# A change to a kernel

A Trainium2 kernel in raw Bass. Each change is traced through the code before it is run; then its result is given, and at the end why.

## The inputs

From the reference program:

~~~python
D_MODEL = 1024
BATCH = 1
SEQ = 256
DEPTH = 2
N_A_LAYERS = DEPTH // 2
N_B_LAYERS = DEPTH - N_A_LAYERS
D_FF = 2816
A_HEADS = 8
A_KEY_DIM = 128
A_VAL_DIM = D_MODEL // A_HEADS
A_FORGET_DIM = A_HEADS * A_KEY_DIM
A_VAL_WIDTH = A_HEADS * A_VAL_DIM
A_IN_WIDTH = 2 * A_FORGET_DIM + 2 * A_VAL_WIDTH
A_CHUNK = 64
B_WINDOWS = (128, 512, 2048)
B_DILATIONS = (1, 4, 16)
B_GROUPS = 3
B_HEADS = 16
B_HEAD_DIM = D_MODEL // B_HEADS
B_QKV_WIDTH = B_GROUPS * B_HEADS * B_HEAD_DIM
B_BLOCK = 128
NUM_BUCKETS = 32
MAX_DISTANCE = 2048
EPS = 1e-6
N_A_LAYERS_2 = DEPTH // 2
N_B_LAYERS_2 = DEPTH - N_A_LAYERS_2
HEAD_DIM = 64
SB_HEADS = D_MODEL // HEAD_DIM
SWA_Q_HEADS = D_MODEL // HEAD_DIM
SWA_KV_HEADS = 4
SWA_GROUP = SWA_Q_HEADS // SWA_KV_HEADS
WINDOW = 128
Q_BLOCK = 128
ROPE_THETA = 10000.0
RMS_EPS = 1e-6
FFN_RES_SCALE = 0.5
_drawn_inputs = setup_inputs
def setup_inputs(seed=0):
    out = dict(first_inputs(seed))
    for name, value in second_inputs(seed + 1).items():
        if name != "x":
            out[name + "_2"] = value
    return out
def setup_inputs(seed=0):
    import zlib
    import numpy as np
    out = dict(_drawn_inputs(seed))
    spreads = {}
    factors = {'k_gain': 3.381,
     'b_q_gain': 3.607,
     'ffn1_norm_2': 6.31,
     'mix_norm_2': 4.928,
     'ffn2_norm_2': 7.312,
     'kv_norm_2': 8.0,
     'swa_sinks_2': 166.074,
     'final_norm_2': 23.987}
    for name, (base, spread) in spreads.items():
        noise = np.random.default_rng([zlib.crc32(name.encode()), seed]).standard_normal(out[name].shape)
        drawn = base * np.exp(spread * noise) if base else spread * noise
        out[name] = __import__('jax').numpy.asarray(drawn.astype(out[name].dtype))
    for name, factor in factors.items():
        out[name] = (out[name] * factor).astype(out[name].dtype)
    return out
~~~

## The kernel

This version passes the check below. Parts that the changes do not touch are left out, as marked.

~~~python
import math
from contextlib import ExitStack
import numpy as np
import concourse.bass as bass
from concourse import mybir
ALU = mybir.AluOpType
ACT = mybir.ActivationFunctionType
AX = mybir.AxisListType
F32 = mybir.dt.float32
F32R = mybir.dt.float32r
I32 = mybir.dt.int32
P = 128
T = 256
D = 1024
KC = D // P
FF = 2816
FC = FF // P
FPAIRS = FC // 2
W2 = 2 * P
NPAIR = KC // 2
# ... lines 21 to 25 left out
HEADS = 16
HD = 64
GROUPS = 3
WINDOWS = (128, 512, 2048)
DILATIONS = (1, 4, 16)
# ... lines 31 to 37 stand in the diff
KV_HEADS = 4
# ... lines 39 to 46 left out
def t5_bucket(dist):
    exact = BUCKETS // 2
    large = exact + (np.log(np.maximum(dist, 1) / exact) / np.log(MAX_DISTANCE / exact) * (BUCKETS - exact)).astype(np.int32)
# ... lines 50 to 56 stand in the diff
for _name, _width in CONST_WIDTHS:
# ... lines 58 to 60 left out
def constants():
# ... lines 62 to 78 left out
    for half in range(2):
# ... lines 80 to 89 left out
    half = HD // 2
    inv_freq = np.float32(ROPE_THETA) ** (-np.arange(half, dtype=np.float32) / np.float32(half))
# ... lines 92 to 104 stand in the diff
    ctx = ExitStack()
    def sb(name, shape, dt=F32, stack=ctx):
        return stack.enter_context(nc.sbuf_tensor(name, shape, dt))
    def sem(name):
        return ctx.enter_context(nc.semaphore(name))
# ... lines 110 to 114 left out
    def stage(name, kind, count, per_fill=1):
# ... lines 116 to 136 left out
    rows = 0
# ... lines 138 to 143 left out
    updates = [
        ("input", [("g", NG(0, 0))]),
        ("down0", [("g", NG(0, 1))]),
        ("hgrn_out", [("g", NG(0, 2))]),
        ("down1", [("g", NG(1, 0)), ("k", GAIN["kv_norm"])]),
        ("down2", [("g", NG(1, 1))]),
# ... lines 150 to 158 left out
    updates = [(n, us) for n, us in updates if n == "input" or n in stages]
# ... lines 160 to 172 left out
    shift = sb("shift", [P, 8])
# ... lines 174 to 187 stand in the diff
    spare.close()
# ... lines 189 to 196 left out
    gains = sb("gains", [P, GAIN_ROWS])
# ... lines 198 to 210 left out
    r_col = sb("r_col", [P, P])
    r_diag = sb("r_diag", [P, P])
# ... lines 213 to 221 left out
    flat = lambda t: t.rearrange("p c t -> p (c t)")
    ident, ones = const("ident"), const("ones")
    region = ExitStack()
# ... lines 225 to 236 left out
    swa_mask = sb("swa_mask", [P, T], F32, region)
    region.close()
    init = ExitStack()
    x_in = sb("x_in", [P, T // P, D], F32, init)
# ... lines 241 to 247 stand in the diff
    OUT_TURNED = (0, 1, 2, 7)
    BANK_LAST = 3
# ... lines 250 to 258 left out
    evac_done = sem("evac_done")
# ... lines 260 to 271 left out
    bias_in, bias_masked, bias_made, bias_copied, bias_stored = [sem(n) for n in ("bias_in", "bias_masked", "bias_made", "bias_copied", "bias_stored")]
# ... lines 273 to 298 left out
    o_ready = sem("o_ready")
# ... lines 300 to 315 left out
    def bank_of(fill):
# ... lines 317 to 322 stand in the diff
        return hT[:, bass.ds(2 * i, 2), part, :]
    def wide(bank, part):
# ... lines 325 to 327 left out
    operand = {"g": (xg_hi, xg_lo), "k": (xk_hi, xk_lo)}
# ... lines 329 to 331 left out
    before = dict(zip(order[1:], order))
    slot0 = lambda n: (n, n // 2, n % 2, kinds[n])
    FIRST_ROWS = GAIN["kv_norm"]
    LATE_LOADS = len(GAIN) - 1 + 5
    region = ExitStack()
# ... lines 337 to 367 left out
    HG_SLOTS = HG_QFI + HG_UNITS
    HG_TICKS = HG_SLOTS + NPAIR
    HG_SCORES = 3
    HG_OUT = 2
# ... lines 372 to 378 stand in the diff
    HG_PAIRED = 6
# ... lines 380 to 401 left out
        return ap.rearrange("p (n b) -> p n b", b=2 * b)[:, :, b * second:b * second + b]
# ... lines 403 to 416 stand in the diff
    dl_rcp = sb("dl_rcp", [P, 2, 2], F32, region)
    dl_oT = [sb(f"dl_oT{n}", [P, KC, T], F32R, region) for n in range(2)]
# ... lines 419 to 425 left out
    dl_bias_in0, dl_bias_in1 = [sem(n) for n in ("dl_bias_in0", "dl_bias_in1")]
    dl_scored, dl_biased, dl_neg, dl_exp, dl_rd, dl_sc0, dl_sc1 = [
        sem(n) for n in ("dl_scored", "dl_biased", "dl_neg", "dl_exp", "dl_rd", "dl_sc0", "dl_sc1")]
    dl_turned, dl_PTd, dl_pv, dl_ohi = [sem(n) for n in ("dl_turned", "dl_PTd", "dl_pv", "dl_ohi")]
    DL_UNIT = 3 * GROUPS
    DL_UNITS = HEADS // 4
    DL_SLOTS = DL_UNIT * DL_UNITS
# ... lines 433 to 441 stand in the diff
    def dl_projected(point):
        if point == 2 * DL_SLOTS - 1:
# ... lines 444 to 447 left out
    def dl_slot(t):
        return t // DL_UNIT, t % DL_UNIT, t % DL_UNIT >= 2 * GROUPS
# ... lines 450 to 467 stand in the diff
    sk_v = sb("sk_v", [P, 2, T // P, 4 * HD], F32, region)
# ... lines 469 to 487 left out
    SK_BANK, SK_OUT = 2, 6
# ... lines 489 to 505 left out
    region = ExitStack()
# ... lines 507 to 513 left out
        sb(n, [P, 2, 2, 4], F32, region) for n in ("sw_max", "sw_nmax", "sw_sum", "sw_sink", "sw_den", "sw_rcp")]
# ... lines 515 to 524 left out
        c, odd = divmod(a, 2)
        return ps[:, SW_BANK + odd, T * c:T * (c + 1)] if tile else ps[:, SW_BANK + 2, P * a:P * (a + 1)]
    def sw_biased(u, a, tile):
        S = sw_S[:, u % 2, :]
# ... lines 529 to 536 left out
    block = ctx.enter_context(nc.Block())
# ... lines 538 to 560 left out
        def twos(name, col, skip=0, count=None):
# ... lines 562 to 612 left out
    def _(pe):
        pe.sem_inc(slot_done, 2)
        pe.sem_inc(first_half_done, 2)
        def products(n, n2, par, kind, hi, lo, fill, bank, wait_x=None, mid=None):
# ... lines 617 to 636 left out
        def value_products(n, n2, par, kind, hi, lo, fill, bank, mid=None):
# ... lines 638 to 655 left out
        def wide_products(n, n2, par, kind, moving, fill, bank, waits, first=True, last=True, chunk0=0, mid=None):
# ... lines 657 to 730 left out
        def hgrn():
# ... lines 732 to 735 left out
            def late(t):
# ... lines 737 to 756 left out
                for hd in hg_heads(t, 3):
# ... lines 758 to 763 left out
                    for half in range(2):
# ... lines 765 to 778 left out
                        E = hg_E[:, hd % HG_DEEP, LEVELS - 2, P * half:P * (half + 1)]
# ... lines 780 to 783 left out
            for t in range(HG_TICKS):
# ... lines 785 to 804 left out
                if t in HG_BIAS_AT:
                    g = HG_BIAS_AT.index(t)
                    if g:
# ... lines 808 to 815 stand in the diff
                slot = dl_projected(point)
                if slot is not None and not dl_slot(slot)[2]:
# ... lines 818 to 825 left out
                for two in dl_due(point, DL_PV):
                    u, c = divmod(two, 2)
                    pe.wait_ge(dl_PTd, 2 * two + 2)
# ... lines 829 to 875 stand in the diff
                    n = st["base"] + t
                    u, j, values = dl_slot(t)
                    hi, lo = operand["k" if values or j % 2 else "g"]
# ... lines 879 to 1076 left out
    def _(act):
        own = CONST_AT["blk64"][0]
        act.dma_start(cst[:, 0:own], io["consts"][:, 0:own]).then_inc(const_in, 16)
        rows = lambda name, n: bass.AP(io[name].tensor, 0, [[P, n], [1, P]])
        act.dma_start(rows_in[0:FIRST_ROWS, :], rows("norm_gain", FIRST_ROWS)).then_inc(rows_arrived, 16)
        nc.scalar.preload_act_table_set("natural_log_exp_and_others")
        def split_high(n, n2, par, kind, halves=(0, 1)):
# ... lines 1084 to 1086 left out
            for half in halves:
# ... lines 1088 to 1090 left out
                nc.scalar.activation(whi[:, par, off:off + size], raw[:, 2 * par + half, :size], ACT.Copy).then_inc(hi_done, 1)
        def high_x(e, m, fill):
# ... lines 1093 to 1099 stand in the diff
                act.wait_ge(ss_ready, e)
            nc.scalar.activation(squares_of[m][:, :], xpair(m), ACT.Square).then_inc(sq_done if m else acc_done, 1)
            for c in range(2 * m, 2 * m + 2) if e == LAST else ():
                col = GAIN["final_norm_2"] + c
                nc.scalar.activation(fin[:, c, :], x[:, c, :], ACT.Copy, scale=gains[:, col:col + 1]).then_inc(final_y, 1)
        def norm(e, cols=T):
# ... lines 1106 to 1151 left out
        def hgrn():
# ... lines 1153 to 1172 left out
            def late(t):
# ... lines 1174 to 1180 left out
                for u in hg_split(t):
                    act.wait_ge(hg_og, u + 1)
                    nc.scalar.activation(hg_oT[0][:, 2 * u:2 * u + 2, :], hg_out[:, 2 * u:2 * u + 2, :], ACT.Copy).then_inc(hg_ohi, 1)
                for hd in hg_heads(t, 4):
                    act.wait_ge(hg_o, hd + 1)
                    if hd:
# ... lines 1187 to 1207 stand in the diff
                    if t % 3 == 2 and t - 1 < HG_PAIRED:
# ... lines 1209 to 1258 left out
                    if t % 3 == 0:
# ... lines 1260 to 1275 stand in the diff
                    n = dl_qk_number(slot)
                    act.wait_ge(dl_ss, n + 1)
                    if n:
                        act.wait_ge(dl_qkd, n)
                    nc.scalar.activation(dl_rr[:, :], ps[:, BANK_SUM, :], ACT.Ln, scale=1.0 / HD, bias=eps[:, :]).then_inc(dl_ln, 1)
                    act.wait_ge(dl_ln, n + 1)
                    nc.scalar.activation(dl_rr[:, :], dl_rr[:, :], ACT.Exp, scale=-0.5).then_inc(dl_rrd, 1)
                for two in dl_due(point, DL_PV):
# ... lines 1284 to 1300 stand in the diff
                        load_bias(hd + 2)
# ... lines 1302 to 1312 left out
            for t in range(DL_TICKS):
                steps(2 * t)
                if t < DL_SLOTS:
                    n = st["base"] + t
                    split_high(n + 2, (n + 2) // 2, n % 2, kinds[n + 2], (0,))
# ... lines 1318 to 1331 stand in the diff
        def stick():
# ... lines 1333 to 1363 left out
                        for tile, name in ((sk_mask, "neg_mask"), (sk_ident, "ident"), (sk_suffix, "neg_suffix"), (sk_ones, "neg_ones")):
# ... lines 1365 to 1417 left out
        for half in range(2):
# ... lines 1419 to 1457 left out
    def _(dve):
        dve.sem_inc(lo_done, 4)
        dve.sem_inc(evac_done, 2)
        def split_low(n, n2, par, kind, halves=(0, 1)):
# ... lines 1462 to 1474 left out
        def low_x(e, m):
            uses = updates[e][1]
            for n, (which, col) in enumerate(uses):
                ready = xg_ready if which == "g" else xk_ready
# ... lines 1479 to 1486 stand in the diff
            if between:
# ... lines 1488 to 1500 left out
        def scaled(out, fill, e, factor=None):
            if factor is None:
                op = nc.vector.tensor_tensor(pair(out), pair(bank_of(fill)), r_of(e), ALU.mult)
# ... lines 1504 to 1515 stand in the diff
            for tt in range(T // P):
                op = nc.vector.tensor_scalar(out[:, tt, :], bank_of(fill)[:, W2 * tt:W2 * (tt + 1)], r_col[:, tt:tt + 1], None, ALU.mult)
            op.then_inc(evac_done, 1)
        def ffn(f):
            st, e = stages[f"up{f}"], reads[f"up{f}"]
            def body(i):
                p = FPAIRS * f + i
                first = isinstance(i, int) and i == 0
# ... lines 1524 to 1566 left out
        def hgrn():
# ... lines 1568 to 1601 left out
            def late(t):
                if t != HG_GATE[-1]:
                    split_outputs(t)
                for hd in hg_heads(t, 5):
                    dve.wait_ge(hg_or, hd + 1)
                    nc.vector.scalar_tensor_tensor(hg_out[:, hd, :], hg_out[:, hd, :], aux[:, HG_NORM:HG_NORM + 1], hg_rms[:, :],
                                                   ALU.mult, ALU.mult).then_inc(hg_on, 1)
                if t == HG_GATE[-1]:
                    split_outputs(t)
# ... lines 1611 to 1617 stand in the diff
                if t < HG_SLOTS:
# ... lines 1619 to 1688 left out
        def dil():
            st, e, ek = stages["dil"], reads["dil"], reads["dil"] - 1
            def steps(point):
                slot = dl_projected(point)
                if slot is not None and not dl_slot(slot)[2]:
                    n, (u, j, _) = dl_qk_number(slot), dl_slot(slot)
                    g = j // 2
                    dve.wait_ge(dl_rrd, n + 1)
                    if j % 2 == 0:
                        if u:
                            dve.wait_ge(dl_scored, 4 * u)
                        op = nc.vector.scalar_tensor_tensor(dl_q[:, g, :], dl_t[:, slot % 2, :], q_gain[:, g:g + 1],
                                                            dl_rr[:, :], ALU.mult, ALU.mult)
                    else:
                        if u > 1:
                            dve.wait_ge(dl_scored, 4 * (u - 1))
                        op = nc.vector.scalar_tensor_tensor(dl_k[:, u % 2, g, :], dl_t[:, slot % 2, :], aux[:, HG_NORM + 1 + g:HG_NORM + 2 + g],
                                                            dl_rr[:, :], ALU.mult, ALU.mult)
                    op.then_inc(dl_qkd, 1)
                for two in dl_due(point, DL_PV):
# ... lines 1709 to 1737 stand in the diff
# ... lines 1738 to 1740 left out
# ... lines 1741 to 1754 stand in the diff
# ... lines 1755 to 1757 left out
                        nc.vector.tensor_tensor(dl_sq_lo[:, :], dl_sq[:, :], dl_sq_hi[:, :].bitcast(F32), ALU.subtract).then_inc(dl_sqlo, 1)
# ... lines 1759 to 1765 stand in the diff
            def late(t):
                for u in sk_scores_at(t):
                    for odd in range(2):
                        own = slice(3 * T * odd, 3 * T * (odd + 1))
# ... lines 1770 to 1912 left out
        norm(LAST, cols=T // P, bank=BANK_LAST)
        dve.wait_ge(final_turned, 1)
        for half in range(2):
# ... lines 1916 to 1918 left out
    def _(pool):
# ... lines 1920 to 1942 left out
        def hgrn():
# ... lines 1944 to 1947 left out
            for t in range(HG_TICKS):
# ... lines 1949 to 1973 left out
                for u in hg_units(t, 0):
# ... lines 1975 to 1977 left out
                    nc.gpsimd.tensor_tensor(out, out, hg_g[:, :], ALU.mult).then_inc(hg_og, 1)
            out_stage("hgrn_out")
# ... lines 1980 to 1989 stand in the diff
        def swa_kv():
            st = stages["swa_kv"]
            pool.wait_ge(evac_done, st["fill"] + 3)
# ... lines 1993 to 2023 left out
INPUTS = [
    "x", "norm_gain", "ffn_w_in", "ffn_w_out", "a_w_in", "a_lb_logits", "a_out_gain", "a_w_out", "kv_norm", "w_kv",
    "k_gain", "b_w_q", "b_q_gain", "b_w_o", "rel_bias", "ffn1_norm_2", "ffn1_w_in_2", "ffn1_w_out_2",
# ... lines 2027 to 2045 stand in the diff
# ... lines 2046 to 2048 left out
~~~

## The check

Each version is built for the chip and then run in the instruction-level simulator with its race detector on. The run must end, and the outputs must be finite and agree with the reference within bounds. A version can fail by a data race, a semaphore race, a deadlock, NaN or inf, wrong values, a read of memory that it has not written, or a refusal by the build. The simulator fills memory that was never written with NaN and refuses most reads of bytes that still belong to an earlier tile. The race detector takes semaphore waits and drains, with what follows from them, as order. Queue order serves between TensorE's matmuls and transposes, except in the row-tile case below; on another engine it does not order a compute instruction's write after an earlier compute instruction's read, whatever the distance. It also counts as data races, when nothing orders them, two engines on one PSUM bank and 32-partition quadrant, reads included; two matmuls from different row tiles of one tiling mode into one bank and quadrant; and two Pool instructions in which different Q7 cores both read or both write the same 16 partitions, the cores being counted from each operand's start partition. A wait on an engine's compute instruction covers its earlier compute instructions. Most reads of SBUF or PSUM bytes last written under another tensor's name are refused, padding included.

## Change 1, to the kernel above

~~~diff
--- before.py
+++ after.py
@@ -31,7 +31,12 @@
 BUCKETS = 32
 MAX_DISTANCE = 2048
 QKV = GROUPS * HEADS * HD
-SWAPPED = 1
+CLASSES = 4
+OF_CLASS = T // CLASSES
+SHIFTS = 2 * CLASSES - 1
+BIAS_AT = ((0, SHIFTS * P), (SHIFTS * P, P), (SHIFTS * P + P, P))
+BIAS_COLS = (SHIFTS + 2) * P
+BIAS_PRODUCTS = (((0, 0, 2 * T),), ((0, 2 * T, SHIFTS * P),), ((1, SHIFTS * P, (SHIFTS + 1) * P), (2, (SHIFTS + 1) * P, BIAS_COLS)))
 A_HEADS = 8
 LEVELS = 8
 HALF_BLOCK = P // 2
@@ -50,7 +55,7 @@
     return np.where(dist < exact, dist, np.minimum(large, BUCKETS - 1)).astype(np.int32)
 CONST_WIDTHS = [
     ("ident", P), ("ones", P), ("blk64", P), ("neg_suffix", P), ("neg_ones", P), ("rot", P), ("dup0", P), ("dup1", P),
-    ("neg_mask", P), ("hg_mask", (LEVELS - 1) * P), ("swa_mask", T), ("cos", T), ("sin", T), ("onehot", GROUPS * 3 * P),
+    ("neg_mask", P), ("hg_mask", (LEVELS - 1) * P), ("swa_mask", T), ("cos", T), ("sin", T), ("onehot", BIAS_COLS),
 ]
 CONST_AT = {}
 _at = 0
@@ -92,13 +97,13 @@
     angle = np.arange(T, dtype=np.float32)[None, :] * inv_freq[i % half][:, None]
     put("cos", np.cos(angle, dtype=np.float32))
     put("sin", np.sin(angle, dtype=np.float32))
-    onehot = np.zeros((BUCKETS + 1, GROUPS, 3 * P), np.float32)
-    dist = T - 1 - np.arange(3 * P)
-    for g, (w, dil) in enumerate(zip(WINDOWS, DILATIONS)):
+    onehot = np.zeros((BUCKETS + 1, BIAS_COLS), np.float32)
+    for (w, dil), (first, cols) in zip(zip(WINDOWS, DILATIONS), BIAS_AT):
+        dist = T - CLASSES - CLASSES * (np.arange(cols) % P) + (CLASSES - 1 - np.arange(cols) // P if dil == 1 else 0)
         valid = (dist >= 0) & (dist <= w) & (dist % dil == 0)
         bucket = t5_bucket(np.maximum(dist, 0))
-        onehot[bucket[valid], g, np.nonzero(valid)[0]] = 1.0
-        onehot[BUCKETS, g] = ~valid
+        onehot[bucket[valid], first + np.nonzero(valid)[0]] = 1.0
+        onehot[BUCKETS, first:first + cols] = ~valid
     put("onehot", onehot)
     return c
 def build_program(nc, io, upto=None):
@@ -174,14 +179,17 @@
     x = sb("x", [P, KC, T])
     xg = sb("xg", [P, KC, 2, T], F32R)
     xg_hi, xg_lo = [xg[:, :, n, :] for n in range(2)]
-    ROW = 3 * P
     REPEAT = P // HEADS
-    BIAS_STORES = 4 * GROUPS
+    NEAR_ROW, FAR_ROW, FAR_STEP = SHIFTS * P, 2 * P, 2 * P + OF_CLASS
+    NEAR_SECOND, FAR_SECOND = OF_CLASS * (NEAR_ROW - 1) + P, OF_CLASS * (FAR_STEP - 1)
+    NEAR_HEAD, FAR_HEAD = NEAR_SECOND + OF_CLASS * NEAR_ROW, P * FAR_STEP
+    FAR_TABLE = HEADS * NEAR_HEAD
+    BIAS_STORES = 4
     spare = ExitStack()
-    bias_rows = sb("bias_rows", [P, GROUPS, ROW], F32, spare)
+    bias_rows = sb("bias_rows", [P, BIAS_COLS], F32, spare)
     rbx = sb("rbx", [BUCKETS + 1, GROUPS * HEADS], F32, spare)
     rbx8 = sb("rbx8", [BUCKETS + 1, GROUPS * P], F32, spare)
-    onehot = sb("onehot", [BUCKETS + 1, GROUPS * ROW], F32, spare)
+    onehot = sb("onehot", [BUCKETS + 1, BIAS_COLS], F32, spare)
     rows_late = sb("rows_late", [P, P], F32, spare)
     aux_in = sb("aux_in", [P, P], F32, spare)
     hg_mask = sb("hg_mask", [P, LEVELS - 1, P], F32, spare)
@@ -241,7 +249,7 @@
     rows_in = sb("rows_in", [P, P], F32, init)
     out_sb = sb("out_sb", [P, T // P, D], F32, init)
     init.close()
-    bias_dram = nc.dram_tensor("bias_by_distance", (GROUPS * HEADS * P * ROW,), F32, kind="Internal").ap()
+    bias_dram = nc.dram_tensor("bias_by_distance", (HEADS * (NEAR_HEAD + FAR_HEAD),), F32, kind="Internal").ap()
     ps = ctx.enter_context(nc.psum_tensor("ps", [P, 8, 2 * T], F32))
     UP_BANKS, DOWN_BANKS = (3, 0), (3, 5)
     X_BANKS = (0, 1, 5, 6)
@@ -317,6 +325,16 @@
         return ps[:, fill % 2, :]
     def pair(ap):
         return ap.rearrange("p (c t) -> p c t", c=2)
+    def by_class(ap):
+        return ap.rearrange("p (c i k) -> p c k i", c=2, k=CLASSES)
+    def classes(ap):
+        return ap.rearrange("p (c k i) -> p c k i", c=2, k=CLASSES)
+    def ordered(ap, e, which):
+        if updates[e][0] != "down1":
+            return ap
+        return ap.rearrange("p (k i) -> p i k", k=CLASSES) if which == "k" else ap.rearrange("p (i k) -> p i k", k=CLASSES)
+    def class_tokens(ap, tile):
+        return ap.rearrange("p (i a r) -> p a r i", a=2, r=2)[:, tile, :, :]
     def r_of(e):
         return r[:, e % 2:e % 2 + 1, :].broadcast_to([P, 2, T])
     def hidden(i, part):
@@ -372,7 +390,7 @@
     HG_VBANK = 7
     HG_BIAS_BANK = 6
     HG_BIAS_AT = (8, 10, 12)
-    HG_BIAS = 8
+    HG_STORE_AT = (12, 13, 14)
     HG_NORM = 2 * A_HEADS
     HG_START = (2, 3, 5, 6, 8, 9, 11, 12)
     HG_GATE = tuple(max(HG_QFI + u + 1, HG_START[2 * u + 1] + 5) for u in range(HG_UNITS))
@@ -403,14 +421,16 @@
     hg_all = ps[:, HG_SCORES:HG_SCORES + 3, :].rearrange("p b n -> p (b n)")
     HG_OWN = (LEVELS - 1) * P
     HG_CROSS = HG_OWN + T
+    DL_TILE = T + P
     region = ExitStack()
     dl_t = sb("dl_t", [P, 2, 2 * T], F32, region)
     dl_q = sb("dl_q", [P, GROUPS, 2 * T], F32, region)
     dl_k = sb("dl_k", [P, 2, GROUPS, 2 * T], F32, region)
-    dl_v = sb("dl_v", [P, 2, GROUPS, T // P, 4 * HD], F32, region)
-    dl_bias = sb("dl_bias", [P, 2, GROUPS, T], F32, region)
-    dl_S = sb("dl_S", [P, 2, 3 * GROUPS * P], F32, region)
-    dl_PT = sb("dl_PT", [P, 2, 3 * GROUPS * P], F32, region)
+    dl_v = sb("dl_v", [P, 2, T // P, 4 * HD], F32, region)
+    dl_w = sb("dl_w", [P, 2, CLASSES, 4 * HD], F32, region)
+    dl_bias = sb("dl_bias", [P, 2, 2 * DL_TILE], F32, region)
+    dl_S = sb("dl_S", [P, 2, 2 * DL_TILE], F32, region)
+    dl_PT = sb("dl_PT", [P, 2, 2 * DL_TILE], F32, region)
     dl_max = sb("dl_max", [P, 2, 2], F32, region)
     dl_nmax = sb("dl_nmax", [P, 2, 2], F32, region)
     dl_sum = sb("dl_sum", [P, 2, 2], F32, region)
@@ -433,9 +453,9 @@
     DL_TICKS = DL_SLOTS + NPAIR
     DL_BANK = 3
     DL_OUT = 7
-    DL_SCORES = (13, 14, 16, 18)
-    DL_SCALE = (14, 15, 17, 19)
-    DL_TURN = (15, 17, 19, 21)
+    DL_SCORES = (13, 17)
+    DL_SCALE = (14, 18)
+    DL_TURN = (16, 20)
     DL_PV = (19, 22)
     def dl_due(point, steps):
         return [len(steps) * u + a for u in range(DL_UNITS) for a, at_half in enumerate(steps) if point == 2 * DL_UNIT * u + at_half]
@@ -450,18 +470,30 @@
     def dl_qk_number(t):
         u, j, _ = dl_slot(t)
         return 2 * GROUPS * u + min(j, 2 * GROUPS)
-    def dl_blocks(ap, keys):
-        at0 = 0 if keys == T else GROUPS * T
-        return ap[:, at0:at0 + GROUPS * keys].rearrange("p (g k) -> p g k", g=GROUPS)
-    dl_ps = ps[:, DL_BANK:DL_BANK + 3, :].rearrange("p b n -> p (b n)")[:, 0:3 * GROUPS * P]
-    def dl_paired(hd):
-        return hd < HEADS - 2
-    def dl_scores(hd, keys):
-        at0, bank = 0 if keys == T else T, DL_BANK + (hd % 2 and dl_paired(hd))
-        return ps[:, bank:bank + GROUPS, at0:at0 + keys]
-    def dl_rows(a, g):
-        odd = (a + (g == SWAPPED)) % 2
-        return slice(HD * odd, HD * (odd + 1))
+    def dl_heads(point, steps):
+        return [hd for two in dl_due(point, steps) for hd in (2 * two, 2 * two + 1)]
+    def dl_probs(ap, tile):
+        return ap[:, 0:DL_TILE] if tile else ap[:, DL_TILE:2 * DL_TILE]
+    def dl_near(tile):
+        return 0 if tile else P
+    def dl_far(tile):
+        return T if tile else 0
+    def dl_split(hd, tile):
+        return hd == HEADS - 1 and tile == 0
+    def dl_scores(hd, tile):
+        if dl_split(hd, tile):
+            return ps[:, DL_BANK:DL_BANK + 3, DL_TILE:]
+        return ps[:, DL_BANK + 2 * (hd % 2) + 1 - tile, 0:DL_TILE].rearrange("p (b n) -> p b n", b=3)
+    def dl_packed(hd):
+        return hd >= HEADS - 2
+    def dl_all_of(hd):
+        return hd - hd % 2 + 2 if dl_packed(hd) else hd + 1
+    def dl_turned_out(hd):
+        first = 2 * DL_TILE * (hd % 2) if dl_packed(hd) else 0
+        bank = DL_BANK if dl_packed(hd) else DL_BANK + 2 * (hd % 2)
+        return ps[:, bank:DL_BANK + 4 if first == 0 else DL_BANK + 3, :].rearrange("p b n -> p (b n)")[:, first:first + 2 * DL_TILE]
+    def dl_rows(hd):
+        return slice(HD * (hd % 2), HD * (hd % 2 + 1))
     region = ExitStack()
     sk_q = sb("sk_q", [P, 2, 2 * T], F32, region)
     sk_k = sb("sk_k", [P, 2, 2 * T], F32, region)
@@ -808,8 +840,11 @@
                         pe.wait_ge(bias_copied, g)
                     else:
                         pe.wait_ge(bias_masked, 2)
-                    nc.tensor.matmul(ps[:, HG_BIAS_BANK, 0:ROW], rbx8[:, P * g:P * (g + 1)], onehot[:, ROW * g:ROW * (g + 1)],
-                                     start=True, stop=True).then_inc(bias_made, 1)
+                    for group, first, end in BIAS_PRODUCTS[g]:
+                        at0 = first - BIAS_PRODUCTS[g][0][1]
+                        mm = nc.tensor.matmul(ps[:, HG_BIAS_BANK, at0:at0 + end - first], rbx8[:, P * group:P * (group + 1)], onehot[:, first:end],
+                                              start=True, stop=True)
+                    mm.then_inc(bias_made, 1)
         def dil():
             st, e, ek = stages["dil"], reads["dil"], reads["dil"] - 1
             def steps(point):
@@ -829,47 +864,76 @@
                     pe.wait_ge(evac_done, st["fill"] + DL_UNIT * u + DL_UNIT - 1 + 3)
                     if c == 0 and u:
                         pe.wait_ge(o_ready, 8 + 2 * u)
-                    for g in range(GROUPS):
-                        for tile in range(2):
-                            for odd in range(2):
-                                v = dl_v[:, u % 2, g, tile, HD * (2 * c + odd):HD * (2 * c + odd + 1)]
-                                at0, n = (T * g, T) if tile == 0 else (GROUPS * T + P * g, P)
-                                mm = nc.tensor.matmul(ps[HD * odd:HD * (odd + 1), DL_OUT, T * (c + 1) - n:T * (c + 1)], v,
-                                                      dl_PT[:, odd, at0:at0 + n], start=g == 0 and tile == 0 and c == 0,
-                                                      stop=g == GROUPS - 1 and tile == 1, tile_position=(0, HD * odd), skip_group_check=True)
+                    for tile in range(2):
+                        for odd in range(2):
+                            v = dl_v[:, u % 2, tile, HD * (2 * c + odd):HD * (2 * c + odd + 1)]
+                            nc.tensor.matmul(ps[HD * odd:HD * (odd + 1), DL_OUT, T * c:T * (c + 1)], v, dl_PT[:, odd, T * tile:T * (tile + 1)],
+                                             start=c == 0 and tile == 0, stop=False, tile_position=(0, HD * odd), skip_group_check=True)
+                    for kind in range(CLASSES):
+                        at0 = OF_CLASS * kind
+                        for odd in range(2):
+                            w = dl_w[:, u % 2, kind, HD * (2 * c + odd):HD * (2 * c + odd + 1)]
+                            mm = nc.tensor.matmul(ps[HD * odd:HD * (odd + 1), DL_OUT, T * c + at0:T * c + at0 + OF_CLASS], w,
+                                                  dl_PT[:, odd, 2 * T + at0:2 * T + at0 + OF_CLASS], start=False, stop=kind == CLASSES - 1,
+                                                  tile_position=(0, HD * odd), skip_group_check=True)
                     mm.then_inc(dl_pv, 1)
-                for hd in dl_due(point, DL_TURN):
-                    u = hd // 4
+                for hd in dl_heads(point, DL_TURN):
                     pe.wait_ge(dl_sc0, hd + 1)
                     pe.wait_ge(dl_sc1, hd + 1)
-                    pe.wait_ge(dl_biased, 2 * min(hd + 2, 4 * u + 4))
-                    if hd:
-                        pe.wait_ge(dl_PTd, hd)
-                    S = dl_S[:, hd % 2, :]
-                    for g in range(GROUPS):
-                        for out, own in ((T * g, dl_blocks(S, P)[:, g, :]), (T * g + P, dl_blocks(S, T)[:, g, 0:P]),
-                                         (GROUPS * T + P * g, dl_blocks(S, T)[:, g, P:T])):
-                            tr = nc.tensor.transpose(dl_ps[:, out:out + P], own, ident)
+                    pe.wait_ge(dl_biased, 2 * (hd - hd % 2 + 2))
+                    if hd > 1:
+                        pe.wait_ge(dl_PTd, hd - hd % 2)
+                    out = dl_turned_out(hd)
+                    for tile in range(2):
+                        probs = dl_probs(dl_S[:, hd % 2, :], tile)
+                        for half in range(2):
+                            near = dl_near(tile) + P * half
+                            nc.tensor.transpose(out[:, T * half + P * tile:T * half + P * (tile + 1)], probs[:, near:near + P], ident)
+                        tr = nc.tensor.transpose(out[:, 2 * T + P * tile:2 * T + P * (tile + 1)],
+                                                 probs[:, dl_far(tile):dl_far(tile) + P], ident)
                     tr.then_inc(dl_turned, 1)
-                for hd in dl_due(point, DL_SCORES):
-                    u, a = divmod(hd, 4)
+                for two in dl_due(point, DL_SCORES):
+                    u, c = divmod(two, 2)
                     pe.wait_ge(dl_qkd, 2 * GROUPS * (u + 1))
-                    if hd:
-                        pe.wait_ge(dl_biased, 2 * hd)
-                    if hd > 1 or a > 1:
-                        pe.wait_ge(dl_PTd, hd if a == 0 else hd - 1)
-                    first = T * (a // 2)
-                    own, alone = ((hd, 0), (hd, SWAPPED)), ((hd, 2),)
-                    if dl_paired(hd):
-                        alone = () if a % 2 else ((hd, 2), (hd + 1, 2))
-                    for pairs in (own, alone):
-                        for tile, keys in ((1, T), (0, P)):
-                            for head, g in pairs:
-                                rows = dl_rows(head % 4, g)
-                                mm = nc.tensor.matmul(dl_scores(head, keys)[:, g, :], dl_q[rows, g, first + P * tile:first + P * (tile + 1)],
-                                                      dl_k[rows, u % 2, g, first:first + keys], start=True, stop=True,
-                                                      tile_position=(rows.start, 0))
-                    mm.then_inc(dl_scored, 1)
+                    if two:
+                        pe.wait_ge(dl_PTd, 2 * two)
+                    def near(hd, tile, half=None):
+                        rows, first = dl_rows(hd), T * c
+                        queries = dl_q[rows, 0, first + P * tile:first + P * (tile + 1)]
+                        if half is None:
+                            out, keys = ps[:, DL_BANK + 2 * (hd % 2) + 1 - tile, dl_near(tile):dl_near(tile) + T], dl_k[rows, u % 2, 0, first:first + T]
+                        else:
+                            out, keys = dl_scores(hd, tile)[:, 1 + half, :], dl_k[rows, u % 2, 0, first + P * half:first + P * (half + 1)]
+                        return nc.tensor.matmul(out, queries, keys, start=True, stop=True, tile_position=(rows.start, 0))
+                    def far(hds, tile):
+                        for g in range(1, GROUPS):
+                            for half in range(2):
+                                for hd in hds:
+                                    rows, at0 = dl_rows(hd), T * c + OF_CLASS * (2 * tile + half)
+                                    bank = DL_BANK if dl_split(hd, tile) else DL_BANK + 2 * (hd % 2) + 1 - tile
+                                    cols = (DL_TILE if dl_split(hd, tile) else dl_far(tile)) + OF_CLASS * (g - 1)
+                                    mm = nc.tensor.matmul(ps[HD * half:HD * (half + 1), bank, cols:cols + OF_CLASS],
+                                                          dl_q[rows, g, at0:at0 + OF_CLASS], dl_k[rows, u % 2, g, at0:at0 + OF_CLASS],
+                                                          start=True, stop=True, tile_position=(rows.start, HD * half))
+                        return mm
+                    even, odd = 2 * two, 2 * two + 1
+                    if odd < HEADS - 1:
+                        for tile in (1, 0):
+                            near(even, tile)
+                            near(odd, tile)
+                        far((even, odd), 1)
+                        far((even, odd), 0).then_inc(dl_scored, 2)
+                    else:
+                        near(even, 1)
+                        near(odd, 1)
+                        near(even, 0)
+                        far((odd,), 1)
+                        far((even,), 1)
+                        far((even,), 0).then_inc(dl_scored, 1)
+                        pe.wait_ge(dl_scored, even + 1)
+                        far((odd,), 0)
+                        near(odd, 0, 0)
+                        near(odd, 0, 1).then_inc(dl_scored, 1)
             pe.wait_ge(xk_ready, k_before[ek] + KC)
             for t in range(DL_TICKS):
                 if t < DL_SLOTS:
@@ -1093,7 +1157,7 @@
             act.wait_ge(evac_done, fill + 3)
             for which, col in updates[e][1]:
                 for c in range(2 * m, 2 * m + 2):
-                    nc.scalar.activation(operand[which][0][:, c, :], x[:, c, :], ACT.Copy,
+                    nc.scalar.activation(ordered(operand[which][0][:, c, :], e, which), ordered(x[:, c, :], e, ""), ACT.Copy,
                                          scale=gains[:, col + c:col + c + 1]).then_inc(xhi_done, 1)
             act.wait_ge(acc_done, NPAIR * e)
             if m == 0 and e:
@@ -1187,21 +1251,24 @@
                         act.wait_ge(hg_oss, hd)
                     nc.scalar.activation(hg_osq[:, :], ps[:, HG_OUT, 0:T], ACT.Square).then_inc(hg_os2, 1)
                     nc.scalar.activation(hg_out[:, hd, :], ps[:, HG_OUT, 0:T], ACT.Copy).then_inc(hg_oc, 1)
-            def store_bias(g, quarter):
-                rows = REPEAT // 2
-                act.dma_start(bass.AP(bias_dram.tensor, HEADS * P * ROW * g + rows * ROW * quarter, [[4 * rows * ROW, P], [ROW, rows], [1, ROW]]),
-                              bias_rows[:, g:g + 1, :].broadcast_to([P, rows, ROW])).then_inc(bias_stored, 16)
+            def store_bias(at0, row, first, head, step):
+                act.dma_start(bass.AP(bias_dram.tensor, first, [[head, HEADS], [step, OF_CLASS], [1, row]]),
+                              bias_rows[0:HEADS, at0:at0 + row].unsqueeze(1).broadcast_to([HEADS, OF_CLASS, row])).then_inc(bias_stored, 16)
             at_mask = CONST_AT["hg_mask"][0]
             act.dma_start(hg_mask[:, :, :].rearrange("p l t -> p (l t)"), io["consts"][:, at_mask:at_mask + (LEVELS - 1) * P]).then_inc(hg_mask_in, 16)
             for t in range(HG_TICKS):
                 if t == 1:
                     act.wait_ge(lb_steps, 2)
                     nc.scalar.activation(lbt[:, 0:2, :], lbt[:, 0:2, :], ACT.Exp).then_inc(lb_exp, 1)
-                for nth in range(BIAS_STORES):
-                    if t == min(HG_BIAS + 2 + nth, HG_TICKS - 4 + nth // 3):
-                        if nth % 4 == 0:
-                            act.wait_ge(bias_copied, nth // 4 + 1)
-                        store_bias(nth // 4, nth % 4)
+                if t == HG_STORE_AT[0]:
+                    act.wait_ge(bias_copied, 2)
+                    store_bias(0, NEAR_ROW, 0, NEAR_HEAD, NEAR_ROW)
+                if t == HG_STORE_AT[1]:
+                    store_bias(0, NEAR_ROW, NEAR_SECOND, NEAR_HEAD, NEAR_ROW)
+                if t == HG_STORE_AT[2]:
+                    act.wait_ge(bias_copied, GROUPS)
+                    for half in range(2):
+                        store_bias(NEAR_ROW, FAR_ROW, FAR_TABLE + FAR_SECOND * half, FAR_HEAD, FAR_STEP)
                 if t < HG_SLOTS:
                     u, j = hg_slot(t)
                     n = st["base"] + t
@@ -1260,16 +1327,23 @@
                         decays(t)
                     if t - 1 in HG_BIAS_AT:
                         g = HG_BIAS_AT.index(t - 1)
+                        first, end = BIAS_PRODUCTS[g][0][1], BIAS_PRODUCTS[g][-1][2]
                         act.wait_ge(bias_made, g + 1)
-                        nc.scalar.activation(bias_rows[:, g, :], ps[:, HG_BIAS_BANK, 0:ROW], ACT.Copy).then_inc(bias_copied, 1)
+                        nc.scalar.activation(bias_rows[:, first:end], ps[:, HG_BIAS_BANK, 0:end - first], ACT.Copy).then_inc(bias_copied, 1)
                 else:
                     late(t)
                     out_slot("hgrn_out", t - HG_SLOTS)
         def dil():
             st = stages["dil"]
             def load_bias(hd):
-                src = bass.AP(bias_dram.tensor, hd * P * ROW + P - 1, [[ROW - 1, P], [HEADS * P * ROW, GROUPS], [1, T]])
-                act.dma_start(dl_bias[:, hd % 2, :, :], src).then_inc((dl_bias_in0, dl_bias_in1)[hd % 2], 16)
+                arrived = (dl_bias_in0, dl_bias_in1)[hd % 2]
+                for block in range(2):
+                    near = bass.AP(bias_dram.tensor, hd * NEAR_HEAD + P * (1 + 2 * block) + OF_CLASS - 1,
+                                   [[NEAR_ROW - 1, P], [P, CLASSES], [1, OF_CLASS]])
+                    act.dma_start(dl_bias[:, hd % 2, DL_TILE * block:DL_TILE * block + T].rearrange("p (k j) -> p k j", k=CLASSES),
+                                  near).then_inc(arrived, 16)
+                far = bass.AP(bias_dram.tensor, FAR_TABLE + hd * FAR_HEAD + OF_CLASS - 1, [[FAR_STEP - 1, P], [P, 2], [1, OF_CLASS]])
+                act.dma_start(dl_bias[:, hd % 2, T:T + P].rearrange("p (g x) -> p g x", g=2), far).then_inc(arrived, 16)
             def steps(point):
                 slot = dl_projected(point)
                 if slot is not None and not dl_slot(slot)[2]:
@@ -1284,17 +1358,17 @@
                     u, c = divmod(two, 2)
                     if c == 1:
                         act.wait_ge(dl_pv, two + 1)
-                        nc.scalar.activation(flat(dl_oT[0][:, 2 * u:2 * u + 2, :]), ps[:, DL_OUT, :], ACT.Copy).then_inc(dl_ohi, 1)
-                for hd in dl_due(point, DL_TURN):
-                    act.wait_ge(dl_turned, hd + 1)
+                        nc.scalar.activation(by_class(flat(dl_oT[0][:, 2 * u:2 * u + 2, :])), classes(ps[:, DL_OUT, :]), ACT.Copy).then_inc(dl_ohi, 1)
+                for hd in dl_heads(point, DL_TURN):
+                    act.wait_ge(dl_turned, dl_all_of(hd))
                     if hd > 1:
                         act.wait_ge(dl_pv, hd // 2)
-                    nc.scalar.activation(dl_PT[:, hd % 2, :], dl_ps, ACT.Copy).then_inc(dl_PTd, 1)
-                for hd in dl_due(point, DL_SCORES):
+                    nc.scalar.activation(dl_PT[:, hd % 2, :], dl_turned_out(hd), ACT.Copy).then_inc(dl_PTd, 1)
+                for hd in dl_heads(point, DL_SCORES):
                     act.wait_ge(dl_neg, hd + 1)
-                    S = dl_S[:, hd % 2, :]
-                    for tile, keys in ((1, T), (0, P)):
-                        ex = nc.scalar.activation(dl_blocks(S, keys), dl_blocks(S, keys), ACT.Exp, bias=dl_nmax[:, hd % 2, tile:tile + 1],
+                    for tile in (1, 0):
+                        probs = dl_probs(dl_S[:, hd % 2, :], tile)
+                        ex = nc.scalar.activation(probs, probs, ACT.Exp, bias=dl_nmax[:, hd % 2, tile:tile + 1],
                                                   accum_out=dl_sum[:, hd % 2, tile:tile + 1])
                     ex.then_inc(dl_exp, 1)
                     if hd + 2 < HEADS:
@@ -1318,14 +1392,10 @@
                     if t == 0:
                         stage_norm("dil")
                         nc.scalar.activation(dl_blk[:, :], const("blk64"), ACT.Copy).then_inc(dl_blkr, 1)
-                    turn_first = dl_slot(t)[1] > 2 * GROUPS
                     if not dl_slot(t)[2]:
                         squared(t)
-                    if turn_first:
-                        steps(2 * t + 1)
                     split_high(n + 2, (n + 2) // 2, n % 2, kinds[n + 2], (1,))
-                    if not turn_first:
-                        steps(2 * t + 1)
+                    steps(2 * t + 1)
                 else:
                     out_slot("dil_out", t - DL_SLOTS)
                     steps(2 * t + 1)
@@ -1479,8 +1549,8 @@
                 for c in range(2):
                     dve.wait_ge(xhi_done, g_before[e] + k_before[e] + 2 * (len(uses) * m + n) + c + 1)
                     hi, lo = [o[:, 2 * m + c, :] for o in operand[which]]
-                    nc.vector.scalar_tensor_tensor(lo, x[:, 2 * m + c, :], gains[:, col + 2 * m + c:col + 2 * m + c + 1],
-                                                   hi.bitcast(F32), ALU.mult, ALU.subtract).then_inc(ready, 1)
+                    nc.vector.scalar_tensor_tensor(ordered(lo, e, which), ordered(x[:, 2 * m + c, :], e, ""), gains[:, col + 2 * m + c:col + 2 * m + c + 1],
+                                                   ordered(hi.bitcast(F32), e, which), ALU.mult, ALU.subtract).then_inc(ready, 1)
         def norm(e, between=None, cols=T, bank=BANK_SUM):
             dve.wait_ge(ss_ready, e + 1)
             nc.vector.tensor_scalar(ms[:, 0:cols], ps[:, bank, 0:cols], 1.0 / D, EPS, ALU.mult, ALU.add).then_inc(ms_ready, 1)
@@ -1504,12 +1574,24 @@
             else:
                 op = nc.vector.scalar_tensor_tensor(pair(out), pair(bank_of(fill)), factor, r_of(e), ALU.mult, ALU.mult)
             op.then_inc(evac_done, 1)
-        def norm_columns(nth, e):
+        def class_values(g, u, fill):
+            for tile in range(2):
+                for half in range(2):
+                    rows, out = slice(HD * half, HD * (half + 1)), slice(HD * (g - 1), HD * g)
+                    op = nc.vector.tensor_scalar(dl_w[out, u % 2, 2 * tile + half, :], bank_of(fill)[rows, W2 * tile:W2 * (tile + 1)],
+                                                 r_col[rows, tile:tile + 1], None, ALU.mult)
+            op.then_inc(evac_done, 1)
+        def scaled_classes(out, source, e):
+            across = r[:, e % 2, :].rearrange("p (i k) -> p k i", k=CLASSES).unsqueeze(1).broadcast_to([P, 2, CLASSES, OF_CLASS])
+            nc.vector.tensor_tensor(classes(out), source, across, ALU.mult).then_inc(evac_done, 1)
+        def norm_columns(nth, e, by_classes=False):
             dve.wait_ge(r_ready, e + 1)
             for tt in range(T // P):
                 if tt or nth:
                     dve.wait_ge(r_col_ready, T // P * nth + tt)
-                nc.vector.tensor_tensor_reduce(r_diag[:, :], r[:, e % 2, P * tt:P * (tt + 1)], ident, 1.0, 0.0, ALU.mult, ALU.max,
+                halves = lambda ap: ap.rearrange("p (r i) -> p r i", r=2)
+                own = class_tokens(r[:, e % 2, :], tt) if by_classes else halves(r[:, e % 2, P * tt:P * (tt + 1)])
+                nc.vector.tensor_tensor_reduce(halves(r_diag[:, :]), own, halves(ident), 1.0, 0.0, ALU.mult, ALU.max,
                                                r_col[:, tt:tt + 1]).then_inc(r_col_ready, 1)
             dve.wait_ge(r_col_ready, T // P * (nth + 1))
         def scaled_values(out, fill):
@@ -1611,7 +1693,8 @@
             nc.vector.memset(rbx[BUCKETS:BUCKETS + 1, :], NEG).then_inc(bias_masked, 1)
             dve.wait_ge(bias_in, 32)
             dve.wait_ge(bias_masked, 1)
-            nc.vector.tensor_copy(rbx8[:, :].rearrange("p (n k) -> p n k", k=REPEAT), rbx[:, :].unsqueeze(2).broadcast_to([BUCKETS + 1, GROUPS * HEADS, REPEAT])).then_inc(bias_masked, 1)
+            nc.vector.tensor_copy(rbx8[:, :].rearrange("p (g k h) -> p g k h", g=GROUPS, k=REPEAT),
+                                  rbx[:, :].rearrange("p (g h) -> p g h", g=GROUPS).unsqueeze(2).broadcast_to([BUCKETS + 1, GROUPS, REPEAT, HEADS])).then_inc(bias_masked, 1)
             stage_norm("hgrn", lambda: split_low(*ahead_of(st, 0, 0), (0,)))
             norm_columns(0, e)
             for t in range(HG_TICKS):
@@ -1709,29 +1792,30 @@
                     u, c = divmod(two, 2)
                     if c == 1:
                         dve.wait_ge(dl_ohi, u + 1)
-                        nc.vector.tensor_tensor(flat(dl_oT[1][:, 2 * u:2 * u + 2, :]), ps[:, DL_OUT, :],
-                                                flat(dl_oT[0][:, 2 * u:2 * u + 2, :]).bitcast(F32), ALU.subtract).then_inc(o_ready, 2)
-                for hd in dl_due(point, DL_SCALE):
+                        nc.vector.tensor_tensor(by_class(flat(dl_oT[1][:, 2 * u:2 * u + 2, :])), classes(ps[:, DL_OUT, :]),
+                                                by_class(flat(dl_oT[0][:, 2 * u:2 * u + 2, :]).bitcast(F32)), ALU.subtract).then_inc(o_ready, 2)
+                for hd in dl_heads(point, DL_SCALE):
                     dve.wait_ge(dl_exp, hd + 1)
                     nc.vector.reciprocal(dl_rcp[:, hd % 2, :], dl_sum[:, hd % 2, :]).then_inc(dl_rd, 1)
                     dve.wait_ge(dl_rd, hd + 1)
-                    own = dl_S[:, hd % 2, 0:GROUPS * T]
+                    own = dl_probs(dl_S[:, hd % 2, :], 1)
                     nc.vector.tensor_scalar(own, own, dl_rcp[:, hd % 2, 1:2], None, ALU.mult).then_inc(dl_sc1, 1)
-                for hd in dl_due(point, DL_SCORES):
-                    dve.wait_ge(dl_scored, hd + 1)
-                    dve.wait_ge((dl_bias_in0, dl_bias_in1)[hd % 2], 16 * (hd // 2 + 1))
+                for hd in dl_heads(point, DL_SCORES):
+                    dve.wait_ge(dl_scored, dl_all_of(hd))
+                    dve.wait_ge((dl_bias_in0, dl_bias_in1)[hd % 2], 48 * (hd // 2 + 1))
                     if hd > 1:
                         dve.wait_ge(dl_turned, hd - 1)
-                    S = dl_S[:, hd % 2, :]
-                    for tile, keys in ((1, T), (0, P)):
-                        nc.vector.tensor_tensor_reduce(dl_blocks(S, keys), dl_scores(hd, keys), dl_bias[:, hd % 2, :, T - keys:T],
+                    for tile in (1, 0):
+                        blocks = lambda ap: ap.rearrange("p (b n) -> p b n", b=3)
+                        bias = dl_bias[:, hd % 2, 0:DL_TILE] if tile else dl_bias[:, hd % 2, T:T + DL_TILE]
+                        nc.vector.tensor_tensor_reduce(blocks(dl_probs(dl_S[:, hd % 2, :], tile)), dl_scores(hd, tile), blocks(bias),
                                                        1.0, -3.0e38, ALU.add, ALU.max, dl_max[:, hd % 2, tile:tile + 1]).then_inc(dl_biased, 1)
                     dve.wait_ge(dl_biased, 2 * hd + 2)
                     nc.vector.tensor_scalar(dl_nmax[:, hd % 2, :], dl_max[:, hd % 2, :], -1.0, None, ALU.mult).then_inc(dl_neg, 1)
             nc.vector.tensor_scalar(q_gain[:, :], aux[:, HG_NORM + 1 + GROUPS:HG_NORM + 1 + 2 * GROUPS], HD ** -0.5, None, ALU.mult).then_inc(q_gain_ready, 1)
             dve.wait_ge(q_gain_ready, 1)
             stage_norm("dil", lambda: split_low(*ahead_of(st, 0, 0), (0,)))
-            norm_columns(1, ek)
+            norm_columns(1, ek, by_classes=True)
             for t in range(DL_TICKS):
                 steps(2 * t)
                 if t < DL_SLOTS:
@@ -1741,14 +1825,19 @@
                     if values:
                         if u > 1:
                             dve.wait_ge(dl_pv, 2 * (u - 1))
-                        scaled_values(dl_v[:, u % 2, j - 2 * GROUPS, :, :], st["fill"] + t)
                         if j == 2 * GROUPS:
+                            scaled_values(dl_v[:, u % 2, :, :], st["fill"] + t)
                             steps(2 * t + 1)
+                        else:
+                            class_values(j - 2 * GROUPS, u, st["fill"] + t)
+                            if j == DL_UNIT - 1:
+                                steps(2 * t + 1)
                     else:
                         earlier = [s for s in range(t) if s % 2 == t % 2 and not dl_slot(s)[2]]
                         if earlier:
                             dve.wait_ge(dl_sqd, dl_qk_number(earlier[-1]) + 1)
-                        scaled(dl_t[:, t % 2, :], st["fill"] + t, ek if j % 2 else e)
+                        bank = bank_of(st["fill"] + t)
+                        scaled_classes(dl_t[:, t % 2, :], classes(bank) if j % 2 else by_class(bank), ek if j % 2 else e)
                     split_low(n + 2, (n + 2) // 2, n % 2, kinds[n + 2], (0,) if t else ())
                     if not values:
                         s = dl_qk_number(t)
@@ -1759,7 +1848,7 @@
                     split_low(n + 2, (n + 2) // 2, n % 2, kinds[n + 2], (1,))
                 else:
                     out_slot("dil_out", t - DL_SLOTS)
-                if t >= DL_SLOTS or dl_slot(t)[1] != 2 * GROUPS:
+                if t >= DL_SLOTS or dl_slot(t)[1] not in (2 * GROUPS, DL_UNIT - 1):
                     steps(2 * t + 1)
         def stick():
             st, e = stages["stick"], reads["stick"]
@@ -1980,10 +2069,10 @@
         def dil():
             st = stages["dil"]
             for point in range(2 * DL_TICKS):
-                for hd in dl_due(point, DL_SCALE):
+                for hd in dl_heads(point, DL_SCALE):
                     pool.wait_ge(dl_rd, hd + 1)
-                    own = dl_S[:, hd % 2, GROUPS * T:]
-                    nc.gpsimd.tensor_tensor(own, own, dl_rcp[:, hd % 2, 0:1].broadcast_to([P, GROUPS * P]), ALU.mult).then_inc(dl_sc0, 1)
+                    own = dl_probs(dl_S[:, hd % 2, :], 0)
+                    nc.gpsimd.tensor_tensor(own, own, dl_rcp[:, hd % 2, 0:1].broadcast_to([P, DL_TILE]), ALU.mult).then_inc(dl_sc0, 1)
             out_stage("dil_out")
         def stick():
             out_stage("stick_out")
@@ -2027,19 +2116,11 @@
     "mix_norm_2", "ffn2_norm_2", "ffn2_w_in_2", "ffn2_w_out_2", "sb_w_qkv_2", "sb_w_o_2", "kv_norm_2", "kv_w_2",
     "swa_w_q_2", "swa_sinks_2", "swa_w_o_2", "final_norm_2",
 ]
-def swapped_heads(w):
-    w = np.array(w)
-    at0 = SWAPPED * HEADS * HD
-    group = w[..., at0:at0 + HEADS * HD]
-    w[..., at0:at0 + HEADS * HD] = group.reshape(*group.shape[:-1], HEADS // 2, 2, HD)[..., ::-1, :].reshape(group.shape)
-    return w
 def kernel(**inputs):
     import concourse.bacc as bacc
     from concourse.bass_utils import run_bass_kernel_spmd
     nc = bacc.Bacc("TRN2", target_bir_lowering=False, num_devices=1)
     arrays = {name: np.ascontiguousarray(inputs[name]) for name in INPUTS}
-    for name in ("b_w_q", "w_kv"):
-        arrays[name] = swapped_heads(arrays[name])
     arrays["consts"] = constants()
     io = {name: nc.dram_tensor(f"in_{name}", a.shape, F32, kind="ExternalInput").ap() for name, a in arrays.items()}
     io["out"] = nc.dram_tensor("out", (1, T, D), F32, kind="ExternalOutput").ap()
~~~

### Trace

1. Hunks in order.
- Constants: `CLASSES=4`, `OF_CLASS=64`, `SHIFTS=7`, `BIAS_COLS=1152`; `onehot` is rebuilt by class.
- Allocation: `bias_rows` and `onehot` get `BIAS_COLS`; `bias_dram` gets near and far tables; `BIAS_STORES` is 4.
- Helpers `by_class`, `classes`, `ordered`, `class_tokens`; `HG_STORE_AT` replaces `HG_BIAS`.
- dl region: `dl_v` shrinks, `dl_w` is new, and `dl_bias`, `dl_S`, `dl_PT` hold 2*384 per head.
- Points: scores 13/17, scale 14/18, turn 16/20, PV 19/22; bank helpers over banks 3..6.
- PE: three bias products, PV in bank 7, turns, scores.
- ACT: ordered `xk`, stores, bias loads, output copies, `turn_first` removed.
- DVE: `class_values`, `scaled_classes`, `norm_columns`, `rbx8` order, steps at slot 8.
- Pool scale width; `swapped_heads` removed.

2. Bias columns. Column q gives dist = 252 - 4(q%128) + 3 - q//128. For query class kq, key class kk and indices iq, ik, this needs shift 3-kq+kk and residue 63-iq+ik, range 0..126. `BIAS_PRODUCTS` widths are 512, 384 and 128+128, each at most one 2 KiB bank. The third has two `start=True` matmuls on disjoint columns. The Trainium skill's PSUM page says `first_mm` clears bits and not data, so the first result stays.

3. Does the partition walk hit stored bytes? `NEAR_ROW=896`, and `NEAR_SECOND=64*895+128=57408`. The first store ends at 57344. Block 0 starts at 128+63: p=0 has shift 1, so kq=2, which is tile 1 half 0. At p=64 the address is 57280+191, which is `NEAR_SECOND`+63: shift 0, kq=3. Block 1 starts at shift 3 (kq=0), and its second half at shift 2 (kq=1). The largest first-half address is 56385+384+63+384+63=57279, stored. Far: step 320, `FAR_SECOND=64*319=20416`; the first store ends at 63*320+256=20416, with no overlap. p=64 reads `FAR_SECOND`+63. All correct.

4. Whose row is stored? `rbx8` becomes `(g k h)`, so output partition h<16 is head h, and the store reads `bias_rows[0:HEADS]`. Copies run at t=9, 11, 13. The t=12 store waits `bias_copied` 2, the t=14 one waits 3. Stores number 1+1+2=4, matching `BIAS_STORES`. Each load adds 3*16=48, and DVE waits `48 * (hd // 2 + 1)`. A parity's next load comes only after `dl_neg`, so increments of two loads never mix. The wait between stores and first loads stands in left-out lines.

5. Token order. For `down1`, `xk` is written through `"p (k i) -> p i k"` from x read as (i k), so position 64k+i holds token 4i+k; `xg` stays natural. Does every consumer follow? In `scaled_classes`, q reads `by_class(bank)`, k reads `classes(bank)`, and r is read as k,i. These are three free dims per operand, which the three 3-D patterns hold. `class_tokens` picks token 4i+2*tile+r for partition 64r+i, which fits the value rows. The output is scattered back by `by_class` on both `dl_oT` parts. Consistent.

6. `dl_w`: group 1 fills partitions 0..63, group 2 fills 64..127, from bank rows 64*half. Reads and writes start at 0 or 64; the only SBUF input is `r_col[rows]`, so no pair of SBUF tensor inputs differs in quadrant. All 128 partitions are written by slots 7 and 8, and PV waits `fill + 9u + 11`, counting slot 8. Reuse waits `dl_pv >= 2*(u-1)`.

7. Score banks. Even head: tile 1 bank 3, tile 0 bank 4; odd: banks 5 and 6. Tile 1: near 0..255, far 256..383. Tile 0: far 0..127, near 128..383. `dl_bias` has near, far, near at 0, 256, 384, so `T:T+DL_TILE` gives far, near. Can two row tiles meet in one bank? Even uses rows 0..63, odd rows 64..127, always in different banks for heads 0..13. For 14/15 the odd tile 0 goes to banks 3, 4, 5 at column 384, and banks 3 and 4 were written by the even row tile. `pe.wait_ge(dl_scored, even + 1)` follows the increment on the last even matmul, and closes it.

8. Counts at 14/15: `dl_all_of` is 16 for both, so DVE touches no bank before the last matmul. PE waits only for its own 15. For earlier pairs the increment is 2, and `hd+1` is satisfied.

9. Turns. Unpacked: heads go to banks 3-4 and 5-6, 768 columns each; PE waits `dl_biased` for both heads. ACT reads 3-4 while PE writes 5-6. Packed: head 15 begins at flat 768, inside bank 4, shared with head 14. ACT waits `dl_turned` 16 for each, so no collision. Each 128-column transpose lies in one bank.

10. PV. Near key halves are at T*half in `dl_PT`, matching `dl_v[tile]`; far queries are at 512+64*kind, keys of groups 1 and 2 on the partition halves of `dl_w`. `start` is set only for c=0, tile 0, per column tile; it clears the bank bits for its quadrants, so c=1 overwrites first and accumulates after. Unit u waits `o_ready >= 8+2u`. All are row tile 0.

11. Deadlock by hand, unit 0: scores 0/1 at 13, exp at 13, scale at 14, turn and copy at 16, scores 2/3 at 17 wait `dl_PTd` 2, available. PV at 19 waits 2; the turn at 20 waits scale 18; its ACT copy waits `dl_pv` 1, from 19. PV at 22 waits 4. In the last unit, scores at 71 wait `dl_PTd` 14, so bank 6 is free before point 72. DVE at slot 8 evacuates first, then awaits `dl_scored`; PE at 17 needs only `dl_qkd` and `dl_PTd`. No cycle.

12. Reuse of single tiles: `dl_S` waits `dl_turned >= hd-1`, which follows `dl_sc0`/`dl_sc1`, covering `dl_rcp` and `dl_sum`. `dl_PT` waits `dl_pv`. Growth is negative: `dl_v`+`dl_w` equals the old 3072 floats, and `dl_S` and `dl_PT` each shrink by 768. Later dl names shift down; neighbours of earlier regions are in left-out lines, as is any further use of `ROW`.

13. Softmax set: 256 near plus 64+64 same-class far keys. Dilations 4 and 16 reach only the query's own class mod 4, so dropped keys had zero weight. Removing `swapped_heads` matches `dl_rows(hd)`, identical for every group.

14. Weighing: no fault was found. The riskiest access is head 15's tile 0 scores in banks 3 and 4 from the other row tile, closed by `pe.wait_ge(dl_scored, even + 1)`. The remaining doubt is aliasing in left-out lines. The forecast is a pass.

Verdict before the run: it passes the check (chance of passing: 80 in 100).

### Result

The version passed the check. It also gave the right result on a Trainium2 chip.

## Why change 1 passed

A near version failed with a data race:

~~~text
PsumBankConflict: PSUM bank conflict (core 0): Activation READ(ps) and the earlier PE WRITE(ps) both use PSUM bank 4, partitions 0-31, and nothing orders them: the earlier instruction is PE instruction #4891 and engine Activation is only synchronized with PE instructions through #4887.
Prior Instruction I-5104 :  PE Matmult out=[dt.float32@ps_set+2432:[[4096, 128], [1, 128]]] in=[dt.float32@cst_set:[[1152, 128], [1, 128]], dt.float32@dl_S_set+768:[[1536, 128], [1, 128]]] start_tensor_calc=True stop_tensor_calc=True is_transpose=True tile_size=(128, 128) tile_position=(0, 0) 
[cut]
~~~

From that version to this one (the hunks that bear on the fault; 3 others are left out):

~~~diff
--- before.py
+++ after.py
@@ -485,7 +485,12 @@
             return ps[:, DL_BANK:DL_BANK + 3, DL_TILE:]
         return ps[:, DL_BANK + 2 * (hd % 2) + 1 - tile, 0:DL_TILE].rearrange("p (b n) -> p b n", b=3)
-    dl_all = ps[:, DL_BANK:DL_BANK + 3, :].rearrange("p b n -> p (b n)")
+    def dl_packed(hd):
+        return hd >= HEADS - 2
+    def dl_all_of(hd):
+        return hd - hd % 2 + 2 if dl_packed(hd) else hd + 1
     def dl_turned_out(hd):
-        return dl_all[:, 2 * DL_TILE * (hd % 2):2 * DL_TILE * (hd % 2 + 1)]
+        first = 2 * DL_TILE * (hd % 2) if dl_packed(hd) else 0
+        bank = DL_BANK if dl_packed(hd) else DL_BANK + 2 * (hd % 2)
+        return ps[:, bank:DL_BANK + 4 if first == 0 else DL_BANK + 3, :].rearrange("p b n -> p (b n)")[:, first:first + 2 * DL_TILE]
     def dl_rows(hd):
         return slice(HD * (hd % 2), HD * (hd % 2 + 1))
@@ -1356,5 +1361,5 @@
                         nc.scalar.activation(by_class(flat(dl_oT[0][:, 2 * u:2 * u + 2, :])), classes(ps[:, DL_OUT, :]), ACT.Copy).then_inc(dl_ohi, 1)
                 for hd in dl_heads(point, DL_TURN):
-                    act.wait_ge(dl_turned, hd + 1)
+                    act.wait_ge(dl_turned, dl_all_of(hd))
                     if hd > 1:
                         act.wait_ge(dl_pv, hd // 2)
@@ -1801,5 +1802,5 @@
                     nc.vector.tensor_scalar(own, own, dl_rcp[:, hd % 2, 1:2], None, ALU.mult).then_inc(dl_sc1, 1)
                 for hd in dl_heads(point, DL_SCORES):
-                    dve.wait_ge(dl_scored, hd + 1)
+                    dve.wait_ge(dl_scored, dl_all_of(hd))
                     dve.wait_ge((dl_bias_in0, dl_bias_in1)[hd % 2], 48 * (hd // 2 + 1))
                     if hd > 1:
~~~

The weakest place is the turning of two heads per point through `ps`, with 768 result columns per head. In the near version `dl_all` packed both heads into banks 3 to 5, so the odd head began at flat column 768, inside bank 4. The even head's last 256 columns are in that bank too. ACT waited only `act.wait_ge(dl_turned, hd + 1)`, so its copy of the even head could run beside the odd head's transposes.

The message fits. `ps_set+2432` is bank 4, column 384, which is flat column 896 = 768 + 128. The input `dl_S_set+768` is the odd head's slot. #4891 is the fourth of its six transposes, and ACT's order reached only #4887, the even head's last.

Now `dl_turned_out` gives heads 0 to 13 whole banks: 3-4 for even, 5-6 for odd. Heads 14 and 15 stay packed, and `act.wait_ge(dl_turned, dl_all_of(hd))` waits for 16 in both cases. The same hazard in the scores of heads 14 and 15, in banks 3 to 5, is closed by `dve.wait_ge(dl_scored, dl_all_of(hd))`. Which even head the message names is not printed.

The rule, two engines on one bank and quadrant, comes from the message, the check text and the Trainium skill's PSUM page.

The trace in hindsight. The forecast was right. Step 9 decided it: separate banks for unpacked heads, and a wait for 16 where head 15 "begins at flat 768, inside bank 4". Step 8 closed the matching score reads, and step 7 the clash of row tiles. The trace ranked step 7's access as riskiest; the near version broke on step 9's.

Recounted: 57408 and 57279 in step 3, `fill` + 9u + 11 in step 6, and 3072 and 768 floats in step 12.

Step 4's wait between stores and loads, and step 12's aliasing and other uses of `ROW`, rested on left-out lines. The pass settles both for the simulator, and the chip result was right too.

To carry over. When two heads' results are packed into adjacent PSUM columns, compute the bank of each head's first and last column. Where they share a bank, check that the reader on another engine waits for the TensorE writes of both heads, not only its own, or that TensorE waits for that reader before it writes the other head's.
